# A change to a kernel

A Trainium2 kernel in raw Bass. Each change is traced through the code before it is run; then its result is given, and at the end why.

## The inputs

From the reference program:

~~~python
D_MODEL = 1024
BATCH = 1
SEQ = 256
DEPTH = 2
N_HEADS = 16
HEAD_DIM = D_MODEL // N_HEADS
N_KV_GROUPS = 4
HEADS_PER_GROUP = N_HEADS // N_KV_GROUPS
N_BRANCH = 3
CMP_LEN = 32
CMP_STRIDE = 16
CMP_HIDDEN = 4 * HEAD_DIM
SLC_LEN = 64
SLC_TOP_N = 16
WINDOW = 512
Q_BLOCK = 64
D_FF = 2816
CONV_WIDTH = 3
RMS_EPS = 1e-6
NEG_INF = -1e30
FORCE_SCORE = 1e30
GRID_W = 64
CTX_LEN = 256
N_MIXERS = 3
Q_BLOCK_2 = 128
ROPE_BASE = 10000.0
NORM_EPS = 1e-6
DIFF_DH = 64
DIFF_HEADS = D_MODEL // (2 * DIFF_DH)
GQA_DH = 128
GQA_HEADS = D_MODEL // GQA_DH
GQA_KV_HEADS = max(GQA_HEADS // 4, 1)
GQA_GROUP = GQA_HEADS // GQA_KV_HEADS
GLA_HEADS = 4
GLA_DK = D_MODEL // 2
GLA_DV = D_MODEL
GLA_DK_H = GLA_DK // GLA_HEADS
GLA_DV_H = GLA_DV // GLA_HEADS
GLA_GATE_RANK = 16
GLA_TAU = 16.0
GLA_CHUNK = 64
FFN_HIDDEN = ((8 * D_MODEL // 3 + 255) // 256) * 256
N_A = len(range(0, DEPTH, N_MIXERS))
N_B = len(range(1, DEPTH, N_MIXERS))
N_C = len(range(2, DEPTH, N_MIXERS))
def setup_inputs(seed=0):
    out = dict(first_inputs(seed))
    for name, value in second_inputs(seed + 1).items():
        if name != "x":
            out[name + "_2"] = value
    return out
def setup_inputs(seed=0):
    import zlib
    import numpy as np
    out = dict(_drawn_inputs(seed))
    spreads = {}
    factors = {'ada_b': 2.814,
     'kv_norm_g': 3.07,
     'kv_ada_b': 8.0,
     'cmp_pos': 3.199,
     'ada_b_2': 5.0,
     'norm1_g_2': 8.0,
     'norm2_g_2': 8.0,
     'diff_q_norm_2': 8.0,
     'diff_k_norm_2': 8.0,
     'diff_lambda_q1_2': 64.0,
     'diff_lambda_k1_2': 64.0,
     'diff_lambda_q2_2': 8.0,
     'diff_lambda_k2_2': 8.0,
     'diff_subln_2': 8.0,
     'gqa_q_norm_2': 8.0,
     'gqa_k_norm_2': 8.0}
    for name, (base, spread) in spreads.items():
        noise = np.random.default_rng([zlib.crc32(name.encode()), seed]).standard_normal(out[name].shape)
        drawn = base * np.exp(spread * noise) if base else spread * noise
        out[name] = jnp.asarray(drawn.astype(out[name].dtype))
    for name, factor in factors.items():
        out[name] = (out[name] * factor).astype(out[name].dtype)
    return out
~~~

## The kernel

This version passes the check below. Parts that the changes do not touch are left out, as marked.

~~~python
from contextlib import ExitStack, contextmanager
import concourse.bass as bass
import numpy as np
from concourse import mybir
F32 = mybir.dt.float32
F32R = mybir.dt.float32r
ALU = mybir.AluOpType
ACT = mybir.ActivationFunctionType
AX_X = mybir.AxisListType.X
P = 128
D = 1024
KC = D // P
# ... lines 13 to 24 left out
CMP_LEN, CMP_STRIDE = 32, 16
N_CMP = (SEQ - CMP_LEN) // CMP_STRIDE + 1
# ... lines 27 to 32 left out
VEC_UNITS = 4
# ... lines 34 to 36 left out
class Tally:
# ... lines 38 to 41 left out
    def done(self, ins, sem, label=None, by=1):
        ins.then_inc(sem, by)
        self.now[sem.name] = self.now.get(sem.name, 0) + by
        if label is not None:
            assert label not in self.marks, label
            self.marks[label] = self.now[sem.name]
    def at(self, label):
        return 1 if self.known is None else self.known[label]
def trace(nc, t, io, out, stop):
    ctx = ExitStack()
    with ctx:
        def sb(name, shape, dt=F32):
            return ctx.enter_context(nc.sbuf_tensor(name, shape, dt))
        def sem(name):
            return ctx.enter_context(nc.semaphore(name))
# ... lines 57 to 66 left out
        diag = sb("diag", [P, 2, 512])
        ident = sb("ident", [P, P])
        ones = sb("ones", [P, P])
        cols = sb("cols", [P, 512])
        modv = sb("modv", [P, 32, 16])
        modc = sb("modc", [P, 3, 16])
# ... lines 73 to 79 left out
        bank_all = ctx.enter_context(nc.psum_tensor("bank", [P, 8, 512], F32))
        bank = [bank_all[:, i, :] for i in range(8)]
        norm_s = sb("norm_s", [P, 8, 8])
        q_scale = sb("q_scale", [P, KC])
        w_landed = [sem(f"w_landed{i}") for i in range(RING)]
        ada_landed = [sem(f"ada_landed{i}") for i in range(ADA_RING)]
        hi_done = sem("hi_done")
        lo_done = sem("lo_done")
        w_used = sem("w_used")
        first_landed = [sem(f"first_landed{n}") for n in range(FIRST)]
        cmp_landed = sem("cmp_landed")
        ada_used = sem("ada_used")
        ada_rowed = sem("ada_rowed")
# ... lines 93 to 98 stand in the diff
        mhi_done = sem("mhi_done")
        mlo_done = sem("mlo_done")
        rows_landed = sem("rows_landed")
        cond_landed = sem("cond_landed")
        x_landed = sem("x_landed")
        late_landed = sem("late_landed")
        tables_landed = sem("tables_landed")
        lam_landed = sem("lam_landed")
        pe_s = sem("pe_s")
        dve_s = sem("dve_s")
        act_s = sem("act_s")
        pool_s = sem("pool_s")
        stored = sem("stored")
# ... lines 112 to 135 left out
        def rv(v):
            return v if v < CMP_AT else v + 1
        def made_by_dve(m):
            return [v for s in subs if s["dv"] for v in range(s["v"], s["v"] + s["nvec"]) if rv(v) < m]
        def rowed(m):
            return m + 1 - len(made_by_dve(m))
        def ring_free(n):
            m = n // VEC_UNITS
            v = m if m < CMP_AT else m - 1
# ... lines 145 to 150 stand in the diff
            return VECS.index(s["v0"] + j)
        def bias_col(p):
            v = VECS[p]
            if v < 9:
                return col_at["ada_b"] + v * KC
            if v < 11:
                return col_at["kv_ada_b"] + (v - 9) * KC
            if v < 20:
                return col_at["ada_b"] + (v - 2) * KC
# ... lines 160 to 173 left out
        def add(kind, w_in, w_out, T, nvec, v0, g_pre, g_post, weight, steps, parts, bsteps, Td=None):
            hb, slots = (2048, 0) if len(subs) in (4, 5, 6) else (0, 0 if (Td or T) == 512 else 2048)
            s = dict(n=len(subs), kind=kind, Td=Td or T, hb=hb, slots=slots, A=1 if len(subs) == 4 else 0, xb=0 if T == 256 and len(subs) not in (3, 4) else 4, cs=(1, 0) if kind == "diff" else (0, 1),
                     ks=[3, 4, 5, 6, 7, 0, 1, 2] if kind == "diff" else list(range(KC)), w_in=w_in, w_out=w_out, T=T, v=N["vec"], nvec=nvec, v0=v0, dv=len(subs) in (0, 1, 2, 4, 6, 8), u=N["unit"], c=N["chunk"],
                     b=N["bstep"], sc=N["silu"], sb=list(N["step"]), g_pre=g_pre, g_post=g_post, weight=weight,
                     post=g_post is not None, late=4 if nvec == 5 else 1 if kind == "conv" else None, units=steps * parts, bsteps=bsteps)
# ... lines 180 to 188 left out
        subs = []
# ... lines 190 to 201 left out
        subs = subs[:stop]
# ... lines 203 to 212 left out
        def for_b(eng, s, f):
            if s["bsteps"] == FC // 2 and not s["dv"]:
# ... lines 215 to 226 left out
        def has_vec(s, i):
            return s["dv"] or s["nvec"] == 3 or s["nvec"] == 1 and i is None
# ... lines 229 to 245 left out
        def after_kv(s):
            return s["n"] > 0 and subs[s["n"] - 1]["kind"] == "kv"
# ... lines 248 to 252 left out
        flat_diag = diag[:, :, :].rearrange("p h d -> p (h d)")
# ... lines 254 to 258 left out
        flat_astat = astat[:, :, :, :].rearrange("p b k r -> p (b k r)")
# ... lines 260 to 293 left out
        def d_max(J, m_=slice(0, 2)):
            return flat_astat[:, J % 4 * 8:J % 4 * 8 + 2][:, m_]
        def d_coef(J):
            return flat_astat[:, J % 4 * 8 + 2:J % 4 * 8 + 3]
        def d_inv(J):
            return flat_astat[:, J % 4 * 8 + 3:J % 4 * 8 + 4]
# ... lines 300 to 305 left out
        acc = [gate_b[:, 1, :], gate_b[:, 0, :]]
        def streams(vi):
            return 2 if subs[8]["v"] <= vi < subs[8]["v"] + subs[8]["nvec"] else 1
        NEG_LAM = stat[:, 30:31]
        SUBLN = stat[:, 27:28]
        def gate_bank(s, h, c=0):
            if s["kind"] == "diff":
                return bank[2 * c + h]
            return bank[h if s["kind"] in ("nsa", "gqa") else 4 + h if s["kind"] == "conv" else 6 + h]
# ... lines 315 to 343 left out
        def xt_pair(c, k):
            z = (4 + 4 * c + k // 4) % 8
            return bank_all[:, z:z + 3:2, k % 4 * P:(k % 4 + 1) * P]
# ... lines 347 to 349 left out
        def st(kind, tt, j):
# ... lines 351 to 368 left out
        at = [KEEP]
# ... lines 370 to 398 left out
        probs = [a.rearrange("p (r s) -> p r s", r=R) for a in
                 (gate_b[:, 0, :], gate_b[:, 1, :], diag[:, :, :].rearrange("p h d -> p (h d)"),
# ... lines 401 to 422 left out
        def load_rows(eng, some, landed_):
            n = 0
            for at, rows, flat in some:
                done = 0
                while done < rows:
# ... lines 428 to 430 left out
                    eng.dma_start(diag[r:r + k, 0, c:c + P], flat[done:done + k, :]).then_inc(landed_, 16)
# ... lines 432 to 435 left out
        def _(sp):
            def load_unit(u, src, k, i=None, per=0, n=None):
# ... lines 438 to 441 left out
                sp.dma_start(dst, src).then_inc(w_landed[s], 16)
            def load_vec(v, src, j, half, i=None):
                for q in (2 * half, 2 * half + 1):
                    n = rv(v) * VEC_UNITS + q
# ... lines 446 to 455 left out
                    a = src[q * 2 * P:(q + 1) * 2 * P, bass.ds(c0, D)].rearrange("(k p) n -> p k n", p=P)
# ... lines 457 to 463 left out
            for n in range(FIRST):
                src, j = ada_src(n // VEC_UNITS)
                q = n % VEC_UNITS
                a = src[q * 2 * P:(q + 1) * 2 * P, j * D:(j + 1) * D].rearrange("(k p) n -> p k n", p=P)
# ... lines 468 to 472 left out
            def load_cmp(prev, s):
# ... lines 474 to 476 left out
                sp.wait_ge(pe_s, t.at((f"s{prev['n']}", "gate", 0, 1)))
                sp.wait_ge(ada_sum, rv(prev["v"] + prev["nvec"] - 1) + 1)
                sp.wait_ge(act_s, t.at((f"s{s['n']}", "xss", 1, 1)))
                for q in range(2):
                    for kv in range(2):
                        for dst, c, sem_ in cmp_places(q, kv):
                            src = io["cmp_w1"][kv][q * D + c.start * P:q * D + c.stop * P, :].rearrange("(c p) h -> p c h", p=P)
                            sp.dma_start(dst.rearrange("p (c h) -> p c h", h=256), src).then_inc(sem_, 16)
            def load_tables(s):
                w = Wide(s)
                prev = subs[s["n"] - 1]
                sp.wait_ge(pe_s, t.at((f"s{prev['n']}", "gate", prev["Td"] // 256 - 1, 1)))
# ... lines 489 to 491 left out
                for k in range(2):
                    src = io[w.norms[k]][0].partition_broadcast(P).unsqueeze(1).broadcast_to([P, w.hh, w.dh])
                    sp.dma_start(flat_diag[:, 512 + k * 256:768 + k * 256].rearrange("p (h d) -> p h d", d=w.dh),
                                 src).then_inc(tables_landed, 16)
# ... lines 496 to 509 left out
            for s in subs:
                u = s["u"]
                if s["kind"] == "ffn":
                    first = ada_src(s["v"])
                    later = ada_src(s["v"] + 1) if s["nvec"] > 1 else (None, 0)
                    def block3(k0, i):
                        for k in range(3):
# ... lines 517 to 522 left out
                            k_vec = (1, 2) if after_kv(s) and i is None else (0, 2) if s["dv"] else (0, 1)
                            if k in k_vec and has_vec(s, i):
                                src, j0 = first if i is None else (later[0], later[1] - 1)
                                load_vec(s["v"], src, j0, k_vec.index(k), i)
# ... lines 527 to 565 left out
        def _(pool):
            g = nc.gpsimd
            g.memset(ones[:, :], 1.0)
            t.done(g.memset(cond[:, :, :, :], 0.0), pool_s, "ones")
            t.done(g.memset(ident[:, :], 0.0), pool_s, "id0")
            pool.wait_ge(pool_s, t.at("id0"))
            t.done(g.affine_select(out=ident[:, :], in_=ident[:, :], compare_op=ALU.not_equal, fill=1.0, base=0,
                                   pattern=[[-1, P]], channel_multiplier=1), pool_s, "ident")
# ... lines 574 to 611 left out
            def nsa_pool(tag):
                for J, (g_, tt, br, nk) in enumerate(nsa_jobs):
                    pool.wait_ge(dve_s, t.at((tag, "coef", J)))
                    pr = nsa_probs(J)[:, :, 0:nk]
                    cf = n_stat(J, 4).unsqueeze(2).broadcast_to([P, R, nk])
# ... lines 617 to 630 left out
        def _(act):
# ... lines 632 to 663 left out
            def y_stats(s, tt):
                tag = f"s{s['n']}"
                if not s["post"]:
                    return
                for h in range(2):
# ... lines 669 to 671 left out
                    t.done(a.activation(junk(h), y_bank(s["Td"], tt, h)[:, :], ACT.Square, accum_out=st(0, tt, h)),
# ... lines 673 to 675 left out
                t.done(a.activation(st(0, tt, 3), st(0, tt, 1), ACT.Sqrt, scale=1.0 / D, bias=st(0, tt, 2)), act_s, (tag, "root", tt))
            def x_norm(prev, s, tt):
# ... lines 678 to 687 left out
                for h in range(2):
                    if mark is not None:
                        act.wait_ge(dve_s, t.at((mark[0], "x", tt, h)))
                    t.done(a.activation(junk(h), xs[:, tt, h * 512:(h + 1) * 512], ACT.Square, accum_out=st(1, tt, h)),
# ... lines 692 to 694 left out
                t.done(a.activation(st(1, tt, 3), st(1, tt, 1), ACT.Sqrt, scale=1.0 / D, bias=st(1, tt, 2)), act_s, (tag, "xroot", tt))
# ... lines 696 to 698 left out
                t.done(a.activation(xn(tt)[:, 512:1024], xs[:, tt, 512:1024], ACT.Copy, scale=st(1, tt, 4)), act_s, (tag, "xnb", tt))
            def affine(s, k):
                tag = f"s{s['n']}"
                act.wait_ge(pe_s, t.at((tag, "tr", 0, k // 4)))
                t.done(a.activation(h32(s, k, 0), xt(s, 0, k), ACT.Identity, scale=modc[:, s["A"], k:k + 1],
                                    bias=modv[:, mv(s, 0), k:k + 1]), act_s, (tag, "h32", k, 0))
# ... lines 705 to 765 left out
            def table(func):
# ... lines 767 to 770 left out
                else:
                    act.wait_ge(pool_s, t.at("ident"))
                t.done(a.activation(stat[:, 26:27], ident[:, 0:1], func), act_s, ("table", n))
            def gate(s, tag, c):
                for h in range(2):
                    act.wait_ge(pe_s, t.at((tag, "gate", c, h)))
                    t.done(a.copy(gate_b[:, c, h * 512:(h + 1) * 512], gate_bank(s, h, c)[:, :]), act_s, (tag, "gateb", c, h))
            def kv_act(s, tag):
                u = s["u"]
                for n in range(6):
# ... lines 781 to 784 left out
                    if n in (2, 4):
                        for q in range(2):
                            act.wait_ge(*unit_part(s, tag, n, q))
                            for src in range(2):
                                for dst in range(2):
                                    ins = a.copy(kT[64 * dst:64 * dst + 64, n // 2 - 1, 2 * q + src, :],
                                                 bank[2 * (n % 2) + q][64 * src:64 * src + 64, 0:256])
# ... lines 792 to 795 left out
            def cmp_act(j):
# ... lines 797 to 802 left out
                else:
# ... lines 804 to 806 left out
                    t.done(a.mul(vc[0:N_CMP, :], bank[4][0:N_CMP, 0:GROUPS * DH], 0.5), act_s, "cmp_kept")
# ... lines 808 to 848 left out
            def wide_act(s, tag):
# ... lines 850 to 853 left out
                for n in range(s["units"] + 1):
                    if n < s["units"]:
# ... lines 856 to 870 left out
                        if n < w.nk:
# ... lines 872 to 877 left out
                            t.done(a.activation(flat_astat[:, 32:32 + k], flat_astat[:, 16:16 + k], ACT.Sqrt), act_s, (tag, "rroot", n))
                    i = n - 1
                    if 0 <= i < w.nk:
                        act.wait_ge(pe_s, t.at((tag, "ut", i)))
                        for c in range(2):
                            k = w.tiles(i) * P
                            if w.diff and i == 0 and c == 0:
                                act.wait_ge(*ring_free(rv(s["v"] - 1) * VEC_UNITS + 3))
# ... lines 886 to 891 left out
            def diff_act(s, tag, w):
                jobs = diff_jobs
                for J in range(len(jobs) + 4):
# ... lines 895 to 911 left out
                    if J == len(jobs) + 2:
                        gate(s, tag, 0)
# ... lines 914 to 923 left out
                gate(s, tag, 1)
# ... lines 925 to 952 left out
            act.wait_ge(pool_s, t.at("ones"))
# ... lines 954 to 958 left out
            for si, s in enumerate(subs):
# ... lines 960 to 966 left out
                if s["kind"] == "ffn":
                    def step(j, i=None):
# ... lines 969 to 980 left out
                        if after_kv(s) and i is None and j < 3:
# ... lines 982 to 999 left out
                if s["kind"] in ("ffn", "conv"):
                    for k in range(s["Td"] // 256):
                        gate(s, tag, k)
                    if T == 512:
                        mid_split(s, 0)
                def turn_over(j, i):
# ... lines 1006 to 1009 left out
                    if j == 0 and i is None and s["kind"] in ("nsa", "gqa"):
                        gate(s, tag, 0)
# ... lines 1012 to 1018 left out
        def _(dve):
# ... lines 1020 to 1034 left out
            def vec_row(vi, i=None, z=4):
                dve.wait_ge(ada_used, ring_free(rv(vi) * VEC_UNITS + 3)[1] + (0 if i is None else i * VEC_UNITS))
                v.tensor_copy(ada_row[:, :], bank[z][:, :]).then_inc(ada_rowed, 1)
            def vec_col(vi, i=None, z=5, o=0):
                dve.wait_ge(ada_sum, rv(vi) + 1 + (0 if i is None else i))
                src = bank[z][:, o:o + 16].rearrange("p (c s h) -> p s h c", c=4, s=2)
                for st in range(2):
                    if i is None:
                        dst, b = modv[:, vi, 8 * st:8 * st + 8], cols[:, bias_col(vi):bias_col(vi) + 8]
                    else:
                        flat = modv[:, :, :].rearrange("p v c -> p (v c)")
                        dst = flat[:, bass.ds(i * 16 + (vi * 16 + 8 * st), 8)]
                        b = cols[:, bass.ds(i * 8 + bias_col(vi), 8)]
                    ins = v.tensor_tensor(dst.rearrange("p (h c) -> p h c", h=2), src[:, st], b.rearrange("p (h c) -> p h c", h=2), ALU.add)
                ins.then_inc(ada_col, 1)
            def acc_ops(vi, ks, i=None):
                b = 0 if VECS[vi] < 20 else 1
                for kk in ks:
                    q, k = kk // 2, kk % 2
                    n = rv(vi) * VEC_UNITS + q
# ... lines 1055 to 1057 left out
                    if kk == 0:
                        dve.wait_ge(ada_sum, rv(vi) + (0 if i is None else i))
                    else:
                        dve.wait_ge(acc_s, acc_base(vi) + kk + (0 if i is None else i * 8))
                    for c in range(streams(vi)):
                        if kk == 0:
                            ins = v.tensor_scalar(acc[c], w, cond[:, b, kk, c:c + 1], None, ALU.mult)
                        else:
                            ins = v.scalar_tensor_tensor(out=acc[c], in0=w, scalar=cond[:, b, kk, c:c + 1], in1=acc[c], op0=ALU.mult, op1=ALU.add)
# ... lines 1067 to 1074 stand in the diff
                        dst = modv[:, :, :].rearrange("p v c -> p (v c)")[:, bass.ds(i * 16 + ((vi - 1) * 16 + 8 * c), 8)]
                        per = bias_col(vi + 1) - bias_col(vi)
                        b = cols[:, bass.ds(i * per + (bias_col(vi) - per), 8)]
                    ins = v.tensor_tensor(dst, src, b, ALU.add)
                ins.then_inc(ada_col, 1)
            def mod_in(s, tag):
                dve.wait_ge(ada_col, max(rv(mv(s, 0)), rv(mv(s, 1))) + 1)
                for st in range(s["T"] // 256):
                    g = cols[:, s["g_pre"]:s["g_pre"] + 8]
                    t.done(v.scalar_tensor_tensor(out=modc[:, s["A"], 8 * st:8 * st + 8], in0=modv[:, mv(s, 1), 8 * st:8 * st + 8],
                                                  scalar=1.0, in1=g, op0=ALU.add, op1=ALU.mult), dve_s, (tag, "A", st))
            def mean(kind, tt, src, mark):
                dve.wait_ge(act_s, t.at(src))
                t.done(v.tensor_scalar(st(kind, tt, 2), st(kind, tt, 0), 1.0 / D, EPS, ALU.mult, ALU.add), dve_s, mark)
            def inverse(kind, tt, src, mark):
                dve.wait_ge(act_s, t.at(src))
                t.done(v.reciprocal(st(kind, tt, 4), st(kind, tt, 3)), dve_s, mark)
# ... lines 1092 to 1097 left out
            def y_update(s, tt):
                tag, T = f"s{s['n']}", s["Td"]
                dve.wait_ge(act_s, t.at((tag, "gateb", T // 256 - 1, 1)))
                for h in range(2):
                    if tt == 1 and h == 0 and early_upd(s):
                        if s["post"]:
                            mean(0, tt, (tag, "ss", tt, 0), (tag, "mean0", tt))
                        continue
                    if s["post"]:
# ... lines 1107 to 1113 left out
                    if s["post"] and h == 0:
                        mean(0, tt, (tag, "ss", tt, 0), (tag, "mean0", tt))
                if s["post"]:
                    inverse(0, tt, (tag, "root", tt), (tag, "yrstd", tt))
                for h in range(2):
                    x = xs[:, tt, h * 512:(h + 1) * 512]
                    dve.wait_ge(dve_s, t.at((tag, "upd", tt, h)))
                    if s["post"]:
                        t.done(v.scalar_tensor_tensor(out=x, in0=upd(h), scalar=st(0, tt, 4), in1=x, op0=ALU.mult, op1=ALU.add),
# ... lines 1123 to 1125 left out
            def x_norm(s, tt, meanwhile=()):
# ... lines 1127 to 1133 left out
                t.done(v.tensor_scalar(xn(tt)[:, 0:512], xs[:, tt, 0:512], st(1, tt, 4), None, ALU.mult), dve_s, (tag, "xn", tt))
                if tight(s):
                    t.done(v.tensor_scalar(xn(tt)[:, 512:1024], xs[:, tt, 512:1024], st(1, tt, 4), None, ALU.mult), dve_s, (tag, "xnb", tt))
# ... lines 1137 to 1140 left out
            def affine(s, k, tt, src_tag):
# ... lines 1142 to 1149 left out
                t.done(v.tensor_scalar(h32(s, k, tt), xt(s, tt, k), modc[:, s["A"], k:k + 1], modv[:, mv(s, 0), k:k + 1], ALU.mult, ALU.add),
                       dve_s, (tag, "h32", k, tt))
            def affine_pair(s, k, c):
# ... lines 1153 to 1157 left out
                t.done(v.tensor_scalar(h32_pair(k), xt_pair(c, k), modc[:, s["A"], 8 * c + k:8 * c + k + 1],
                                       modv[:, mv(s, 0), 8 * c + k:8 * c + k + 1], ALU.mult, ALU.add), dve_s, (tag, "h32", k, c))
# ... lines 1160 to 1202 left out
                    if second_pairs(s):
                        for k in s["ks"]:
                            lo_pair(s, k, s["cs"][1])
                    split(nu + 1)
            def gate(s, tag, st):
                if st == 0:
                    dve.wait_ge(ada_col, rv(mv(s, 2)) + 1)
                gv = modv[:, mv(s, 2), 8 * st:8 * st + 8]
# ... lines 1211 to 1224 stand in the diff
                    split(u + n + AHEAD)
                    if n in (0, 2) and s["n"] + 1 < len(subs):
                        for k in range(KC):
                            affine(subs[s["n"] + 1], k, n // 2, tag)
                    if n < 2:
                        for q in range(2):
                            dve.wait_ge(*unit_part(s, tag, n, q))
                            for src in range(2):
                                b = bank[2 * (n % 2) + q][64 * src:64 * src + 64, 0:256]
                                v.tensor_copy(kc2[0:64, n, 2 * q + src, 0:256], b)
                                ins = v.tensor_copy(kc2[64:128, n, 2 * q + src, 0:255], b[:, 1:256])
                            t.done(ins, dve_s, (tag, "ev", n, q))
                    if n in (3, 4):
                        kv = n - 3
                        dve.wait_ge(dve_s, t.at((tag, "ev", kv, 1)))
                        for c in range(16):
                            src = kc2[:, kv, :, 2 * c:2 * c + CMP_STRIDE * (N_CMP - 1) + 1:CMP_STRIDE]
                            col = col_at["cmp_pos"] + kv * 16 + c
                            ins = v.tensor_scalar(blk[:, kv, c, :].rearrange("p (g n) -> p g n", g=GROUPS), src,
# ... lines 1244 to 1254 left out
            def cmp_gelu_end():
                dve.wait_ge(act_s, t.at("cmp_tanh"))
                v.scalar_tensor_tensor(out=hg, in0=hx2, scalar=1.0, in1=hx, op0=ALU.add, op1=ALU.mult).then_inc(ada_col, 1)
            def nsa_dve(s, tag):
# ... lines 1259 to 1271 left out
                for J in range(len(jobs) + 3):
                    if J < len(jobs):
# ... lines 1274 to 1283 left out
                        if br == 0:
                            dve.wait_ge(dve_s, t.at((tag, "least", J, R - 1)))
                            least = n_stat(J, 0).unsqueeze(2).broadcast_to([P, R, nk])
# ... lines 1287 to 1294 left out
                    if 0 <= J - 1 < len(jobs):
# ... lines 1296 to 1299 left out
                        if br == 0:
                            t.done(v.reduce_sum(den, nsa_probs(i)[:, :, 0:nk], AX_X), dve_s, (tag, "den", i))
# ... lines 1302 to 1317 left out
            def wide_dve(s, tag):
# ... lines 1319 to 1322 left out
                if w.diff:
# ... lines 1324 to 1326 left out
                    t.done(v.reduce_sum(stat[:, 28:30], lam_in[:, 0:4:2, :], AX_X), dve_s, (tag, "lsum"))
# ... lines 1328 to 1336 left out
                def make_tables(k):
                    cg, sg, gain = w.tables(4 * k)
                    for tt in range(2):
                        cos = flat_diag[:, tt * dh:(tt + 1) * dh].unsqueeze(1).broadcast_to([P, hh, dh])
                        ins = v.tensor_tensor(cg[:, tt * 256:(tt + 1) * 256].rearrange("p (h d) -> p h d", h=hh), cos,
                                              gain.rearrange("p (h d) -> p h d", h=hh), ALU.mult)
                        for a_ in range(2):
                            for part in range(2):
                                o = a_ * 2 * q4 + part * q4
                                out_ = sg[:, tt * 256:(tt + 1) * 256].rearrange("p (h d) -> p h d", h=hh)[:, :, o:o + q4]
                                sin = flat_diag[:, 256 + tt * dh + o:256 + tt * dh + o + q4].unsqueeze(1).broadcast_to([P, hh, q4])
                                g0 = a_ * 2 * q4 + (1 - part) * q4
                                gg = gain[:, g0:g0 + q4].unsqueeze(1).broadcast_to([P, hh, q4])
# ... lines 1350 to 1352 left out
                for n in range(s["units"]):
                    split(u + n + AHEAD)
                    if n < w.nk:
# ... lines 1356 to 1360 left out
                        t.done(v.reduce_sum(flat_astat[:, 0:k], w.sq[:, 0:nt * WCOL].rearrange("p (n d) -> p n d", d=dh), AX_X), dve_s, (tag, "rsum", n))
                        dve.wait_ge(dve_s, t.at((tag, "rsum", n)))
                        t.done(v.tensor_scalar(flat_astat[:, 16:16 + k], flat_astat[:, 0:k], 1.0 / dh, EPS, ALU.mult, ALU.add), dve_s, (tag, "rmean", n))
                        dve.wait_ge(act_s, t.at((tag, "rroot", n)))
                        t.done(v.reciprocal(flat_astat[:, 48:48 + k], flat_astat[:, 32:32 + k]), dve_s, (tag, "rinv", n))
                        dve.wait_ge(dve_s, t.at((tag, "rinv", n)))
                        rs = flat_astat[:, 48:48 + k].unsqueeze(2).broadcast_to([P, k, dh])
# ... lines 1368 to 1370 left out
                        if nt == 4:
                            c3 = nat[:, 512:1024].rearrange("p (t c) -> p t c", t=2)
                            v.tensor_tensor(c3, c3, gain.unsqueeze(1).broadcast_to([P, 2, WCOL]), ALU.mult)
# ... lines 1374 to 1386 left out
            def diff_dve(s, tag, w):
                jobs = diff_jobs
                def osum(h):
                    dve.wait_ge(act_s, t.at((tag, "osq", h)))
                    t.done(v.reduce_sum(ada_row[:, 4 * h:4 * h + 4], silu_t[:, h % 2, :].rearrange("p (t d) -> p t d", t=4), AX_X), dve_s, (tag, "osum", h))
                for J in range(len(jobs) + 1):
                    if J < len(jobs):
# ... lines 1394 to 1398 left out
                        t.done(v.reduce_max(d_max(J), bank_all[:, 2 * b:2 * b + 2, 0:nk], AX_X, negate=True), dve_s, (tag, "neg", J))
                    if J == len(jobs):
                        gate(s, tag, 0)
# ... lines 1402 to 1413 left out
                gate(s, tag, 1)
# ... lines 1415 to 1423 left out
                for h in range(8):
                    o = w.qT[:, h, :].rearrange("p (t d) -> p t d", t=4)
                    rs = ada_row[:, 96 + 4 * h:100 + 4 * h].unsqueeze(2).broadcast_to([P, 4, P])
                    t.done(v.tensor_tensor(o, o, rs, ALU.mult), dve_s, (tag, "on", h))
            def gqa_dve(s, tag, w):
                jobs = gqa_jobs
                for J in range(len(jobs) + 1):
                    if J < len(jobs):
                        b = J % 2
                        dve.wait_ge(pe_s, t.at((tag, "s", J)))
                        t.done(v.reduce_max(astat[:, b, 0, 0:1], bank[b][:, :], AX_X), dve_s, (tag, "max", J))
# ... lines 1435 to 1455 left out
            for si, s in enumerate(subs):
                tag = f"s{si}"
                if s["A"] == 0:
# ... lines 1459 to 1463 left out
                    if si and subs[si - 1]["late"]:
                        acc_col(subs[si - 1]["v"] + subs[si - 1]["late"], pause_bank(s))
                u, c, T = s["u"], s["c"], s["T"]
                if s["kind"] == "ffn":
                    def step(j, i=None):
                        split(u + 2 * j + 2, i, 6)
                        split(u + 2 * j + 3, i, 6)
                        if j == 10 and T == 512:
                            gate(s, tag, 1)
# ... lines 1473 to 1477 left out
                            else:
                                dve.wait_ge(w_used, u + 2 * j + 2 + k)
                            o = (2 * j + q) * T if i is None else i * (6 * T) + (2 * j + q) * T
                            v.tensor_tensor(mid[:, bass.ds(o, T)], silu_t[:, q, 0:T], bank[2 + q][:, 0:T], ALU.mult).then_inc(mid_done, 1)
                    def block3(j0, i):
                        for j in range(3):
                            step(j, i)
                            if after_kv(s) and i is None and j == 0:
# ... lines 1486 to 1492 stand in the diff
                                    cmp_gelu_end()
                            elif j == 1 and has_vec(s, i):
                                vec_row(s["v"], i)
                        if has_vec(s, i) and not s["dv"]:
                            vec_col(s["v"], i)
                    for_steps(dve, s, block3)
                    for j in (9, 10):
                        if j == 10:
                            gate(s, tag, 0)
                            if T == 256:
# ... lines 1503 to 1509 stand in the diff
                    w0 = col_at["a_conv"]
# ... lines 1511 to 1517 stand in the diff
                            mid_split(s, 0)
                        for q in range(2):
                            n = c + 2 * j + q
                            k = 2 * j + q
                            cs, vp = silu_t[:, q, 0:256], conv_t[:, q, 0:258]
                            y1, y2 = silu_t[:, q, 256:512], silu_t[:, q, 0:256]
                            L = lambda x: (tag, x, k)
                            if k >= 2:
# ... lines 1526 to 1549 left out
                        if j == 2:
                            gate(s, tag, 0)
# ... lines 1552 to 1561 left out
                def turn_over(j, i):
# ... lines 1563 to 1566 left out
                    if j == 0 and i is None and s["kind"] in ("nsa", "gqa"):
                        gate(s, tag, 0)
# ... lines 1569 to 1572 left out
                    if s["nvec"] == 5:
                        if j < 2:
                            acc_ops(s["v"] + 3, (6 + j,))
                        if j == 3:
                            acc_col(s["v"] + 3, 2)
# ... lines 1578 to 1584 left out
        def _(pe):
            m = nc.tensor
            def vec_acc(vi, half, i=None, z0=4, qs=None):
                b = 0 if VECS[vi] < 20 else 1
                for q in qs or (2 * half, 2 * half + 1):
                    n = rv(vi) * VEC_UNITS + q
                    s = n % ADA_RING
                    if n < FIRST and i is None:
                        src = ada_first[n]
                        pe.wait_ge(first_landed[n], 16)
                    else:
                        src = ada[:, s, :]
                        pe.wait_ge(ada_landed[s], landed(n) + (0 if i is None else i * (16 * VEC_UNITS // ADA_RING)))
                    for k in range(2):
                        for h in range(2):
                            z = 32 * (2 * k + h)
                            ins = m.matmul(bank[z0][z:z + 32, :], cond[:, b, 2 * q + k, :],
                                           src[:, k * D + h * 512:k * D + (h + 1) * 512],
                                           start=(q == 0), stop=(q == VEC_UNITS - 1), tile_position=(0, z))
                    ins.then_inc(ada_used, 1)
            def vec_sum(vi, i=None, z=5, o=0):
                k = 0 if i is None else i
                if vi or i is not None:
                    pe.wait_ge(ada_col, rv(vi) + k)
                pe.wait_ge(ada_rowed, rowed(rv(vi)) + k)
                for c in range(4):
                    ins = m.matmul(bank[z][:, o + 4 * c:o + 4 * c + 4], ada_row[:, c * P:(c + 1) * P], sel[:, :], start=True, stop=True)
                ins.then_inc(ada_sum, 1)
            def acc_sum(vi, z, i=None):
                pe.wait_ge(acc_s, acc_base(vi) + (8 if i is None else i * 8))
# ... lines 1615 to 1622 stand in the diff
                if first and T == 512:
                    tag = f"s{s['n']}"
                    pe.wait_ge(dve_s, t.at((tag, "h32", ks[3], s["cs"][1])))
                    for part in range(2):
                        for k in ks:
                            h0 = s["hb"] + k * T
                            wh = w_hi[:, slot, k * WCOL + q * P:k * WCOL + (q + 1) * P]
                            wl = w_lo[:, slot, k * WCOL + q * P:k * WCOL + (q + 1) * P]
                            if part == 0:
# ... lines 1632 to 1662 left out
                    m.matmul(dst[:, 0:T], wh, h_hi[:, h0:h0 + T], start=(k == ks[0]), stop=False)
                    m.matmul(dst[:, 0:T], wh, h_lo[:, h0:h0 + T], start=False, stop=False)
                    ins = m.matmul(dst[:, 0:T], wl, h_hi[:, h0:h0 + T], start=False, stop=(k == ks[-1]))
                return ins
            def turn(s, tt):
                tag = f"s{s['n']}"
                for h in range(2):
                    pe.wait_ge(*((dve_s if tight(s) else act_s, t.at((tag, "xnb", tt))) if h else (dve_s, t.at((tag, "xn", tt)))))
                    for k in range(4 * h, 4 * h + 4):
# ... lines 1672 to 1682 stand in the diff
                nb = s["bsteps"]
                o = s["slots"]
                u = s["u"] + s["units"]
                pe.wait_ge(ada_col, rv(s["v"] + (0 if s["kind"] == "conv" else 2 if s["dv"] else s["nvec"] - 1)) + 1)
                if s["kind"] in ("ffn", "conv"):
                    pe.wait_ge(act_s, t.at((tag, "gateb", T // 256 - 1, 1)))
                if T == 512 and s["kind"] == "ffn":
                    pe.wait_ge(mid_done, s["c"] + 2 * s["bsteps"])
                def ready(j, i=None):
# ... lines 1692 to 1723 left out
                if s["kind"] in ("nsa", "gqa"):
                    gate(s, tag, 0)
# ... lines 1726 to 1728 left out
                if s["dv"]:
                    for j in range(2, nb - 2):
                        step(j, None)
                        if j == 2 and s["nvec"] == 5:
                            pe.wait_ge(mid_done, s["c"] + 2 * nb)
                            acc_sum(s["v"] + 3, 2)
# ... lines 1735 to 1779 left out
            def kv_pe(s, tag):
                u, T = s["u"], s["T"]
                for n in range(6):
                    pe.wait_ge(lo_done, u + n + 1)
                    if n == 1:
                        pe.wait_ge(ada_col, rv(subs[s["n"] - 1]["v"] + 4) + 1)
# ... lines 1786 to 1802 left out
            def cmp_first(tag):
# ... lines 1804 to 1815 left out
                m.matmul(bank[6][0:64, 0:64], ones[:, 0:64], ones[:, 0:64], start=True, stop=True).then_inc(ada_sum, 1)
            def cmp_turn():
                pe.wait_ge(ada_col, CMP_AT + 1)
                for hc in range(2):
                    ins = m.transpose(bank[5][:, hc * P:(hc + 1) * P], hg[:, hc * P:(hc + 1) * P], ident[:, :])
# ... lines 1821 to 1833 left out
            def nsa_pe(s, tag):
# ... lines 1835 to 1853 left out
                def free_slot(n):
                    if n >= 2:
                        what, i, kt = nsa_slots[n - 2]
                        if what == "v":
                            pe.wait_ge(ada_col, rv(s["v"] + i) + 1)
                        else:
                            pe.wait_ge(dve_s if kt else act_s, t.at((tag, "evac", n - 2)))
                for J in range(len(jobs) + 4):
# ... lines 1862 to 1875 left out
                    if 0 <= J - 3 < len(jobs):
# ... lines 1877 to 1879 left out
                        for kt in range((nk + P - 1) // P):
# ... lines 1881 to 1883 left out
                            for r in range(R):
                                ins = m.transpose(bank[4 + n % 2][0:w, turned_at(r):turned_at(r) + P], nsa_probs(i)[:, r, kt * P:kt * P + w], ident[:, :])
# ... lines 1886 to 1890 left out
                    if J in nsa_vec:
                        vi, q = s["v"] + nsa_vec[J][0], nsa_vec[J][1]
                        if q == 0 and vi > s["v"]:
                            pe.wait_ge(ada_rowed, rowed(rv(vi - 1)))
# ... lines 1895 to 1913 left out
            def wide_pe(s, tag):
                w, u = Wide(s), s["u"]
                for n in range(s["units"] + 1):
# ... lines 1917 to 1935 left out
                    if 0 <= i < w.nk:
# ... lines 1937 to 1939 left out
                        for c in range(2):
                            for tt in range(w.tiles(i)):
                                o = tt * WCOL + c * P
                                ins = m.transpose(bank[4 + c][:, tt * P:(tt + 1) * P], w.nat(i)[:, o:o + P], ident[:, :])
# ... lines 1944 to 1950 left out
                for J in range(len(jobs) + lag + 1):
# ... lines 1952 to 1964 left out
                    if 0 <= J - lag < len(jobs):
                        i = J - lag
                        h, tt, k0 = jobs[i]
                        src, dst = (probs_d[(i + 2) % 4][0], bank[4 + i % 2]) if w.diff else (probs_g[i % 2], bank[2 + i % 2])
# ... lines 1969 to 1971 left out
                        for kt in range(4 - k0):
                            ins = m.transpose(dst[:, kt * P:(kt + 1) * P], src[:, kt * P:(kt + 1) * P], ident[:, :])
                        t.done(ins, pe_s, (tag, "jt", i))
                    if w.diff and J == len(jobs) + 2:
                        pe.wait_ge(act_s, t.at((tag, "exp", len(jobs) - 1)))
                        gate(s, tag, 0)
# ... lines 1978 to 1992 left out
                if w.diff:
                    gate(s, tag, 1)
                    for h in range(8):
# ... lines 1996 to 2000 left out
                        for tt in range(4):
                            ins = m.transpose(bank[h % 4][:, tt * P:(tt + 1) * P], w.qT[:, h, tt * P:(tt + 1) * P], ident[:, :])
# ... lines 2003 to 2007 left out
            pe.wait_ge(pool_s, t.at("ident"))
            n_c = pieces[3][0]
            t.done(m.transpose(bank[7][:, 0:n_c], diag[0:n_c, 0, 0:P], ident[0:n_c, 0:n_c]), pe_s, "cond_t")
# ... lines 2011 to 2015 left out
            for b in range((ncol + P - 1) // P):
                rows = min(P, ncol - b * P)
                ins = m.transpose(bank[6][:, b * P:b * P + rows], diag[0:rows, 0, b * P:(b + 1) * P], ident[0:rows, 0:rows])
# ... lines 2019 to 2024 left out
            def fills(s):
                return s is not None and s["n"] > 0 and s["nvec"] > 0 and s["xb"] == 0 and s["kind"] != "nsa" and not s["dv"]
            for si, s in enumerate(subs):
                tag = f"s{si}"
                u, c, T = s["u"], s["c"], s["T"]
                def up_step(j, i, parts, banks, first, also=None):
                    k = 0 if i is None else i * 3
                    for part in range(parts):
                        n = u + parts * j + part
                        pe.wait_ge(lo_done, n + 1 + k * parts)
                        for q in range(2):
                            if s["kind"] == "ffn":
                                if part == 0 and (s["sc"] + 2 * j + q >= 2 or i is not None):
                                    pe.wait_ge(silu_done, s["sc"] + 2 * j + q - 1 + 2 * k)
                                if part == 1 and (c + 2 * j + q >= 2 or i is not None):
                                    pe.wait_ge(mid_done, c + 2 * j + q - 1 + 2 * k)
                            elif j:
                                if part < 2:
                                    pe.wait_ge(dve_s, t.at((tag, "v", 2 * (j - 1) + q)))
                                else:
                                    pe.wait_ge(mid_done, c + 2 * (j - 1) + q + 1)
                            ins = cols_product(s, bank[banks[part] + q], n % RING, q, first and part == 0 and q == 0)
                            ins.then_inc(w_used if q else part_done[part], 1)
                            if also:
                                for f in also.get((part, q), ()):
                                    f()
                if s["kind"] == "ffn":
                    def block3(j0, i):
                        for j in range(3):
                            first = i is None and j == 0
                            if j < 2 and has_vec(s, i) and not first and not s["dv"]:
                                vec_acc(s["v"], j, i)
                            also = None
                            if after_kv(s) and i is None:
                                kv_tag = f"s{s['n'] - 1}"
# ... lines 2060 to 2066 stand in the diff
                        if has_vec(s, i) and not s["dv"]:
# ... lines 2068 to 2074 stand in the diff
                        also[0, 1] = (lambda: gate(s, tag, 0),)
                        also[1, 0] = (lambda: gate(s, tag, 1),)
                    up_step(10, None, 2, (0, 2), False, also)
                elif s["kind"] == "conv":
                    v0 = s["v"]
                    def early_gate():
                        pe.wait_ge(ada_col, rv(v0) + 1)
# ... lines 2082 to 2088 stand in the diff
                    continue
                elif s["kind"] == "nsa":
                    nsa_pe(s, tag)
                elif s["kind"] in ("diff", "gqa"):
                    wide_pe(s, tag)
                nxt = subs[si + 1] if si + 1 < len(subs) else None
                n_tiles = s["Td"] // P
                def after(tt):
                    if nxt and n_tiles == 4 and tt >= 2:
                        turn(nxt, tt - 2)
                down(s, tag, after, nxt)
                if nxt:
                    turn(nxt, n_tiles - 2)
                    if s["late"]:
                        acc_sum(s["v"] + s["late"], pause_bank(nxt))
# ... lines 2104 to 2121 left out
def program(nc, shapes, marks):
    io = {n: nc.dram_tensor(f"in_{n}", shapes[n], F32, kind="ExternalInput").ap() for n in NAMES + ["rope64", "rope128"]}
# ... lines 2124 to 2137 left out
~~~

## The check

Each version is built for the chip and then run in the instruction-level simulator with its race detector on. The run must end, and the outputs must be finite and agree with the reference within bounds. A version can fail by a data race, a semaphore race, a deadlock, NaN or inf, wrong values, a read of memory that it has not written, or a refusal by the build. The simulator fills memory that was never written with NaN and refuses most reads of bytes that still belong to an earlier tile.

## Change 1, to the kernel above

~~~diff
--- before.py
+++ after.py
@@ -93,6 +93,7 @@
         ada_sum = sem("ada_sum")
         ada_col = sem("ada_col")
         acc_s = sem("acc_s")
+        acc_red = sem("acc_red")
         part_done = [sem(f"part_done{i}") for i in range(3)]
         silu_done = sem("silu_done")
         mid_done = sem("mid_done")
@@ -145,6 +146,11 @@
             if m != CMP_AT and v in made_by_dve(m + 1):
                 return acc_s, 8 * len(made_by_dve(m)) + 2 * (n % VEC_UNITS) + 2
             return ada_used, n + 1 - VEC_UNITS * len(made_by_dve(m))
+        def reduced(v):
+            late = [s["v"] + s["late"] for s in subs if s["late"]]
+            return len([x for x in made_by_dve(rv(v) + 1) if x not in late])
+        def is_late(v):
+            return v in [s["v"] + s["late"] for s in subs if s["late"]]
         def acc_base(v):
             return 8 * len(made_by_dve(rv(v)))
         def mv(s, j):
@@ -1067,8 +1073,16 @@
                     ins.then_inc(acc_s, 1)
             def acc_col(vi, z, i=None):
                 dve.wait_ge(ada_sum, rv(vi) + (1 if i is None else i))
+                if not is_late(vi):
+                    for c in range(streams(vi)):
+                        src = bank_all[:, z + 2 * c:z + 2 * c + 2, :].rearrange("p b (k q) -> p (b k) q", q=P)
+                        ins = v.reduce_sum(flat_astat[:, 8 * c:8 * c + 8], src, AX_X)
+                    ins.then_inc(acc_red, 1)
+                    dve.wait_ge(acc_red, reduced(vi) + (0 if i is None else i - 1))
                 for c in range(streams(vi)):
-                    src = bank[z][:, 32 * c:32 * c + 32].rearrange("p (c j) -> p c j", j=4)[:, :, 0]
+                    src = flat_astat[:, 8 * c:8 * c + 8]
+                    if is_late(vi):
+                        src = bank[z][:, 32 * c:32 * c + 32].rearrange("p (c j) -> p c j", j=4)[:, :, 0]
                     if i is None:
                         dst, b = modv[:, vi, 8 * c:8 * c + 8], cols[:, bias_col(vi):bias_col(vi) + 8]
                     else:
@@ -1211,14 +1225,6 @@
                 if s["post"]:
                     t.done(v.scalar_tensor_tensor(out=modc[:, 2, 8 * st:8 * st + 8], in0=gv, scalar=s["weight"],
                                                   in1=cols[:, s["g_post"]:s["g_post"] + 8], op0=ALU.mult, op1=ALU.mult), dve_s, (tag, "G", st))
-                    gv = modc[:, 2, 8 * st:8 * st + 8]
-                    dve.wait_ge(dve_s, t.at((tag, "G", st)))
-                for h in range(2):
-                    if st:
-                        dve.wait_ge(pe_s, t.at((tag, "gate", st - 1, h)))
-                    for k in range(4):
-                        ins = v.tensor_scalar(diag[:, h, k * P:(k + 1) * P], ident[:, :], gv[:, 4 * h + k:4 * h + k + 1], None, ALU.mult)
-                    t.done(ins, dve_s, (tag, "diag", st, h))
             def kv_dve(s, tag):
                 u = s["u"]
                 for n in range(6):
@@ -1486,7 +1492,7 @@
                                 cmp_gelu()
                             if s["dv"]:
                                 if j == 0 and i is not None:
-                                    acc_col(s["v"], 5, i)
+                                    acc_col(s["v"], 4, i)
                                 if j < 2:
                                     acc_ops(s["v"], range(4 * j, 4 * j + 4), i)
                                 if after_kv(s) and i is None and j == 0:
@@ -1503,7 +1509,7 @@
                                 mid_split(s, 0)
                         step(j)
                         if s["dv"] and j == 9:
-                            acc_col(s["v"] + 2, 5)
+                            acc_col(s["v"] + 2, 4)
                         if s["nvec"] == 5:
                             acc_ops(s["v"] + 3, range(0, 4) if j == 9 else range(4, 6))
                 elif s["kind"] == "conv":
@@ -1511,7 +1517,7 @@
                     for j in range(4):
                         split(u + 3 * j + 2)
                         if j == 3:
-                            acc_col(s["v"], 5)
+                            acc_col(s["v"], 4)
                         split(u + 3 * j + 3)
                         split(u + 3 * j + 4)
                         if j == 3:
@@ -1615,8 +1621,11 @@
                 pe.wait_ge(ada_col, rv(vi) + (0 if i is None else i - 1))
                 for st in range(streams(vi)):
                     for c in range(KC):
-                        o = 32 * st + 4 * c
-                        ins = m.matmul(bank[z][:, o:o + 4], acc[st][:, c * P:(c + 1) * P], ones[:, 0:4], start=True, stop=True)
+                        if is_late(vi):
+                            o = 32 * st + 4 * c
+                            ins = m.matmul(bank[z][:, o:o + 4], acc[st][:, c * P:(c + 1) * P], ones[:, 0:4], start=True, stop=True)
+                        else:
+                            ins = m.transpose(bank[z + 2 * st + c // 4][:, c % 4 * P:(c % 4 + 1) * P], acc[st][:, c * P:(c + 1) * P], ident[:, :])
                 ins.then_inc(ada_sum, 1)
             def cols_product(s, dst, slot, q, first=False):
                 T, ks = s["T"], s["ks"]
@@ -1672,11 +1681,18 @@
                         ins = m.transpose(xt(s, tt, k), xn(tt)[:, k * P:(k + 1) * P], ident[:, :])
                     t.done(ins, pe_s, (tag, "tr", tt, h))
             def gate(s, tag, c):
+                if s["post"]:
+                    gv = modc[:, 2, 8 * c:8 * c + 8]
+                    pe.wait_ge(dve_s, t.at((tag, "G", c)))
+                else:
+                    gv = modv[:, mv(s, 2), 8 * c:8 * c + 8]
+                    pe.wait_ge(ada_col, rv(mv(s, 2)) + 1)
                 for h in range(2):
                     if c:
                         pe.wait_ge(act_s, t.at((tag, "gateb", c - 1, h)))
-                    pe.wait_ge(dve_s, t.at((tag, "diag", c, h)))
-                    t.done(m.matmul(gate_bank(s, h, c)[:, :], ones[:, :], diag[:, h, :], start=True, stop=True), pe_s, (tag, "gate", c, h))
+                    for k in range(4):
+                        ins = m.transpose(gate_bank(s, h, c)[:, k * P:(k + 1) * P], gv[:, 4 * h + k:4 * h + k + 1].broadcast_to([P, P]), ident[:, :])
+                    t.done(ins, pe_s, (tag, "gate", c, h))
             def down(s, tag, after, after_s):
                 T = s["Td"]
                 n_tiles = T // P
@@ -2060,7 +2076,7 @@
                                 also = ({(0, 1): (lambda: pe.wait_ge(act_s, t.at((kv_tag, "ev", 5, 0))),)},
                                         {(1, 1): (cmp_turn,)}, {(1, 0): (cmp_second,)})[j]
                             elif s["dv"] and j == 0 and i is not None:
-                                also = {(0, 1): (lambda: acc_sum(s["v"], 5, i),)}
+                                also = {(0, 1): (lambda: pe.wait_ge(act_s, t.at("cmp_kept")) if after_kv(s) else None, lambda: acc_sum(s["v"], 4, i))}
                             elif first and s["nvec"] and not fills(s) and not s["dv"]:
                                 also = {(0, 0): (lambda: vec_acc(s["v"], 0),)}
                             up_step(j, i, 2, (0, 2), first, also)
@@ -2068,7 +2084,7 @@
                             vec_sum(s["v"], i)
                     for_steps(pe, s, block3)
                     also = {}
-                    up_step(9, None, 2, (0, 2), False, {(0, 1): (lambda: acc_sum(s["v"] + 2, 5),)} if s["dv"] else None)
+                    up_step(9, None, 2, (0, 2), False, {(0, 1): (lambda: acc_sum(s["v"] + 2, 4),)} if s["dv"] else None)
                     if T == 256:
                         also[1, 0] = (lambda: gate(s, tag, 0),)
                     else:
@@ -2082,7 +2098,7 @@
                         gate(s, tag, 0)
                     up_step(0, None, 3, (0, 2, 6), True)
                     up_step(1, None, 3, (0, 2, 6), False)
-                    up_step(2, None, 3, (0, 2, 6), False, {(1, 1): (lambda: acc_sum(v0, 5),)})
+                    up_step(2, None, 3, (0, 2, 6), False, {(1, 1): (lambda: acc_sum(v0, 4),)})
                     up_step(3, None, 3, (0, 2, 6), False, {(2, 0): (early_gate,)})
                 elif s["kind"] == "kv":
                     kv_pe(s, tag)
~~~

### Trace

1. Hunks in order.
- A semaphore `acc_red` is added.
- `reduced(v)` counts DVE-made vectors that are not late, and `is_late(v)` is added.
- `acc_col` gains a `reduce_sum` over banks z, z+1 (and z+2, z+3 for two streams) into `flat_astat[:, 0:16]`, an increment and a wait.
- DVE `gate` loses the `diag` products, the `G` wait, the wait on the previous PE gate, and the marks `"diag"`.
- `acc_col` takes z=4 in place of 5 in the ffn block, at j == 9 and in conv.
- `acc_sum` writes 8 transposes of 128 columns per stream into `bank[z + 2*st + c//4]`. Late vectors keep the old matmul.
- PE `gate` waits `G` (post) or `ada_col` (no post), then does four transposes of a broadcast column per half.
- PE `acc_sum` calls take z=4, with a `cmp_kept` wait after kv.

2. Values of the new gate. A transpose gives `in_.T @ ident`, so out[p, j] = in[j, p] = gv[j, 4h+k] on every p. The old ones-times-diag product gave the same number. The input is SBUF fp32 with free step 0 and partitions on dim 0. The output is fp32, 4 x 128 = 512 columns in one bank. The Trainium skill's PSUM page allows the transpose output in the input dtype. Nothing accumulates across the four disjoint column ranges.

3. Values of the new sum. For chunk c, out[d, p] = acc[p, 128c + d]. The view "p b (k q) -> p (b k) q" has steps 512 and 128 with k = 4, so it merges, and the reduce over q gives the eight columns in c order. That equals the old product with ones.

4. `acc_red` counts. With i None, `acc_col` waits `reduced(vi)`, which includes vi. In the looped block, i=1 handles vector v and waits reduced(v)+0, and i=2 handles v+1 and waits reduced(v)+1. At j=9 it waits reduced(v+2), two above reduced(v). Only DVE increments, in program order. The wait also gives the same-engine read-after-write that the VectorE page demands. Closed.

5. `flat_astat` overlaps `d_max` and the wide statistics. Those belong to the attention subs. A following ffn begins only after PE products, ACT gate copies and x updates that descend from them. No printed reader remains open.

6. Does z=2 with transposes overrun? `acc_sum(s["v"] + 3, 2)` is not late (late is 4), so it now fills banks 2 and 3. The wait `mid_done, c + 2 * nb` covers the last reads of both `bank[2 + q]`. `y_bank` is left out, but `down` waits for the gate copies from banks 4 to 7 before it starts, which fits y there. Bank 3 looks free; the deciding line is left out.

7. Conv: acc now uses banks 4 and 5, and the gate uses `4 + h`. `early_gate` waits `ada_col >= rv(v0)+1`, incremented after the add that consumes the reduce. Banks 4 and 5 have been read by then. Closed.

8. After kv: `cmp_act` reads bank 4 for `vc`, and the PE now waits `cmp_kept` before the first looped `acc_sum`. ACT runs `cmp_act` in the first block, whose PE partners were issued earlier, so there is no cycle.

9. WAR on `modc[:, 2, ...]`, which the PE now reads. The next sub's `G` follows `y_update`, which waits `gateb` of the last c, and that waits for the PE gate. Closed.

10. Which subs have no post? `VECS` values split as 9 `ada`, 2 `kv_ada`, 9 `ada`, then 12 of the second program. This fits subs ffn, conv, ffn, kv, ffn, nsa, ffn, diff, ffn, gqa, ffn, so sub 8 is the second program's ffn after diff. Its parameters listed in the inputs are `norm1_g_2` and `norm2_g_2`, with no post norm. The `add` calls are left out, so post=False for sub 8 is an inference. `streams` returns 2 exactly for sub 8, and `dv` holds for 8.

11. Banks for sub 8. With two streams, `acc_sum(s["v"] + 2, 4)` writes banks 4, 5 for st=0 and 6, 7 for st=1. Formerly both streams lay in bank 5. The ffn gate bank is `6 + h`, again 6 and 7. Is the gate write ordered after DVE's reduce of banks 6 and 7?

12. PE order with T=512: step 9 (0,1) issues `acc_sum(v+2, 4)`. Step 10 part 0 issues q=0 and q=1, then `also[0, 1]` calls `gate(s, tag, 0)`. DVE order: `step(9)`, then `acc_col(v+2, 4)`, then j == 10 `gate(s, tag, 0)`, then `step(10)`. The old PE gate waited `(tag, "diag", 0, h)`, made in DVE's gate after `acc_col`, so the order held. The bank move came together with removal of that wait.

13. Other waits between them:
- Step 10 part 0 waits `lo_done >= u+21`. Step 9 on DVE calls `split(u + 20)` and `split(u + 21)` before `acc_col`.
- `silu_done` at part 0 asks for ACT's step 9 values.
- Part 1 of step 9 asks `mid_done` of c+17 and c+18, both from step 8.
- Nothing here lies after `acc_col(v+2)`.
- The gate itself at c=0 with no post waits only `ada_col >= rv(mv(s, 2)) + 1`.

14. Which vector is mv(s, 2)? `return VECS.index(s["v0"] + j)` places it by `VECS`, whose list is left out. Conv's `early_gate` waits `rv(v0)+1`, the count of the sub's first vector, which does not show which vector its gate reads. Shift and scale are needed before a sub starts, so sub 8 likely makes its own gate first and then the next shift and scale. For sub 8 that gives mv(s, 2) = v, satisfied in the looped block at i=1, two vectors before v+2. If the gate were instead v+2, the wait would close the hazard.

15. Hence the PE can transpose into bank 6 and then 7 while DVE's `reduce_sum` of stream 1 still reads them. `acc_sum`'s `ada_sum` increment orders the reduce after its own transposes only. The later `down` wait on `ada_col` for v+2 comes after the gate. The PSUM page calls two engines on one bank and quadrant a collision.

16. The `gate_b` alias: `acc[1]` is `gate_b[:, 0, :]`, overwritten by ACT's copy after the PE gate. The acc transposes precede it on the PE, and MATMULs complete in program order. Closed. Diff's gate follows the last `exp`, which covers banks 0 to 3. The gqa gate in banks 0 and 1 follows transposes that need the exps. Left-out lines there prevent a full closing.

17. Weighing: values, counts and operands hold. The one fault found is banks 6 and 7 in sub 8, step 10: the gate transposes against DVE's reduce for v+2, with nothing ordering them once the `diag` wait is gone. It rests on sub 8 having no post norm and its gate being its first vector, both strongly suggested. The forecast is a data race on PSUM.

Verdict before the run: it fails with a data race (chance of passing: 24 in 100).

### Result

The version failed with a data race.

~~~text
PsumBankConflict: PSUM bank conflict (core 0): PE WRITE(bank) and the earlier DVE READ(bank) both use PSUM bank 6, partitions 0-31, and nothing orders them: the earlier instruction is DVE instruction #1610 and engine PE is only synchronized with DVE instructions through #1605.
Prior Instruction I-7947 : DVE TensorReduce out=[dt.float32@astat_set+8:[[64, 128], [1, 8]]] in=[dt.float32@bank_set+3072:[[4096, 128], [128, 8], [1, 128]]] op=AluOpType.add axis=AxisListType.X  update:S[acc_red]++1
Current Instruction I-18705 :  PE Matmult wait:S[ada_col]>=30 out=[dt.float32@bank_set+3072:[[4096, 128], [1, 128]]] in=[dt.float32@ident_set:[[128, 128], [1, 128]], dt.float32@modv_set+448:[[512, 128], [0, 128]]] start_tensor_calc=True stop_tensor_calc=True is_transpose=True tile_size=(128, 128) tile_position=(0, 0) 
~~~

## Trying a fix

Step 15 found this fault: the transpose waiting `ada_col` >= 30 reads `modv` column 448 = 28·16, writes bank 6 and meets DVE TensorReduce #1610, unordered beyond #1605. The gate must await v+2's `ada_col`, incremented after its reduce; no-post dv ffn subs need only this.

~~~diff
--- before.py
+++ after.py
@@ -1687,5 +1687,6 @@
                 else:
                     gv = modv[:, mv(s, 2), 8 * c:8 * c + 8]
-                    pe.wait_ge(ada_col, rv(mv(s, 2)) + 1)
+                    seen = s["v"] + 2 if s["kind"] == "ffn" and s["dv"] else mv(s, 2)
+                    pe.wait_ge(ada_col, rv(max(seen, mv(s, 2))) + 1)
                 for h in range(2):
                     if c:
~~~

The add that raises `ada_col` for v+2 follows the `acc_red` wait, so both reduces have left banks 6 and 7 before the gate writes. DVE reaches that add after `step(9)`, needing only PE work issued before the gate, and `down` already asks for the same count, so a deadlock is unlikely. The main risk is a second fault in the later gqa or ffn subs, whose gates also lost the `diag` wait. Chance of passing: 77 in 100.

The patched version passed the check.

The run confirms that the added wait cures the race and that no second fault stops this check; the patched version was not run on a chip. "Both reduces have left banks 6 and 7" is inexact: stream 0 reads banks 4 and 5. "Must await" is too strong: waiting for `acc_red` at `reduced(s["v"] + 2)` would order the banks too. The patch orders slightly more than the fault needs, since the gate also waits for the add that follows the reduce.

## Why change 1 failed

Two engines' accesses to one PSUM bank in the same 32-partition quadrant need an order, whatever the columns; the message names bank 6, partitions 0-31, and here the bytes overlap too. Before the change the sums lay in bank 5, and the PE's wait on `"diag"`, which DVE made after `acc_col`, kept the gate behind them. The Trainium skill's PSUM page says that overlap in one bank and quadrant raises `PSUM_COLLISION` and corrupts reads, so a chip would be harmed if the two overlap in time. A gate that ran wholly before the reduce would overwrite sums not yet read.

The trace in hindsight. The forecast was right: steps 12 and 15 decide the case and hold. Steps 10 and 14 inferred from left-out `add` calls and `VECS` that sub 8 has no post norm and that its gate vector comes before `v + 2`. The message settles the first, since the transpose reads `modv` and not `modc`. Its `ada_col` wait, too low to cover the reduce, bears out the second; that the gate's vector is exactly `v` stays likely. Steps 6 (`y_bank`, bank 3) and 16 (diff and gqa) rested partly on left-out lines. The patched version, which leaves those places alone, passed the check.

To carry over. When a change moves a PSUM result into banks that a later product also writes, or drops a wait that kept such a product behind the result's reader on another engine, check that the waits left to the later writer cover the last read of those banks, in the two-stream case too.
